# A change to a kernel

A Trainium2 kernel in Tile. Each change is traced through the code before it is run; then its result is given, and at the end why.

## The inputs

From the reference program:

~~~python
D_MODEL = 1024
BATCH = 1
SEQ = 256
DEPTH = 1
D_MIX = 512
N_BRANCH = 3
GLA_HEADS = 4
GLA_DK = 64
GLA_DV = 128
GLA_RANK = 16
GLA_TAU = 16.0
GLA_CHUNK = 64
POOL_WINDOWS = (2, 4, 8, 16)
POOL_GROUPS = 4
POOL_GC = D_MIX // POOL_GROUPS
MOBA_HEADS = 8
MOBA_DH = D_MIX // MOBA_HEADS
MOBA_BLOCK = 256
MOBA_TOPK = 3
MOBA_QBLOCK = 128
D_FF = -(-8 * D_MODEL // (3 * 256)) * 256
EPS = 1e-6
NEG = -1e30
IN_SIZES = (GLA_HEADS * GLA_DK, GLA_HEADS * GLA_DK, GLA_HEADS * GLA_DV, GLA_RANK,
            GLA_HEADS * GLA_DV, D_MIX, D_MIX, D_MIX, D_MIX, N_BRANCH * D_MODEL)
D_IN = sum(IN_SIZES)
D_FF_2 = 2816
HEAD_DIM = 64
NSA_HEADS = 8
NSA_KV_GROUPS = 2
NSA_HPG = NSA_HEADS // NSA_KV_GROUPS
CMP_BLOCK = 32
CMP_STRIDE = 16
CMP_HIDDEN = 256
SEL_BLOCK = 64
SEL_TOP_N = 16
SEL_Q_BLOCK = 64
WINDOW = 512
WIN_Q_BLOCK = 128
FOX_HEADS = 8
FOX_Q_BLOCK = 128
MEM_LEN = 256
MEM_HEADS = 4
MEM_HEAD_DIM = D_MODEL // MEM_HEADS
NUM_BUCKETS = 32
MAX_DISTANCE = 128
RMS_EPS = 1e-6
def setup_inputs(seed=0):
    out = dict(first_inputs(seed))
    for name, value in second_inputs(seed + 1).items():
        if name != "x":
            out[name + "_2"] = value
    return out
def setup_inputs(seed=0):
    import zlib
    import numpy as np
    out = dict(_drawn_inputs(seed))
    spreads = {}
    factors = {'gla_b_g': 2.933,
     'ffn1_norm_2': 8.0,
     'mix_norm_2': 8.0,
     'cmp_pos_k_2': 8.0,
     'cmp_pos_v_2': 3.42,
     'mem_q_norm_2': 8.0,
     'mem_kv_norm_2': 8.0,
     'ffn2_norm_2': 23.991,
     'final_norm_2': 8.378}
    for name, (base, spread) in spreads.items():
        noise = np.random.default_rng([zlib.crc32(name.encode()), seed]).standard_normal(out[name].shape)
        drawn = base * np.exp(spread * noise) if base else spread * noise
        out[name] = __import__('jax').numpy.asarray(drawn.astype(out[name].dtype))
    for name, factor in factors.items():
        out[name] = (out[name] * factor).astype(out[name].dtype)
    return out
~~~

## The kernel

This version passes the check below. Parts that the changes do not touch are left out, as marked.

~~~python
from contextlib import ExitStack
import numpy as np
import concourse.bacc as bacc
import concourse.bass as bass
import concourse.tile as tile
from concourse import mybir
from concourse.bass_utils import run_bass_kernel_spmd
F32 = mybir.dt.float32
F32R = mybir.dt.float32r
U32 = mybir.dt.uint32
AF = mybir.ActivationFunctionType
OP = mybir.AluOpType
AX = mybir.AxisListType
PSUM = bass.MemoryType.PSUM
T = 256
D = 1024
KD = D // 128
# ... lines 18 to 20 left out
WT = 2080
WB = 7
GLA_SLOTS = (128, 1, 2, 4, 8, 16, 32, 64, 129)
NCMP = 15
# ... lines 25 to 30 left out
def shape_constants():
# ... lines 32 to 62 left out
    cols = np.concatenate([np.arange(128), np.arange(256)])[None, :]
# ... lines 64 to 67 left out
    y = np.arange(384)
    ohr = np.zeros((33, 384), f)
    dist = 255 - y
    ohr[t5_bucket(dist), y] = dist >= 0
    ohr[32] = np.where(dist < 0, NEG, 0)
    c["oh_tok"] = ohr
    xx = np.arange(512)
    dist = xx - 256
    ohb = np.zeros((33, 512), f)
    ohb[t5_bucket(dist), xx] = dist >= 0
    ohb[32] = np.where(dist < 0, NEG, 0)
    c["oh_cmp"] = ohb
    tt = (np.arange(2)[None, :, None] * 128 + p[:, None, None])
# ... lines 81 to 86 stand in the diff
    return c
def build(nc, tc, I, out, stop=None, taps=None):
    es = ExitStack()
    with es:
        _build(nc, tc, I, out, es, stop, taps or {})
def _build(nc, tc, I, out, es, stop, taps):
    P = lambda name, bufs=1, **kw: es.enter_context(tc.tile_pool(name=name, bufs=bufs, **kw))
    wp = P("w")
    cp = P("c")
    xp = P("x")
    hp = P("h")
    sm = P("s")
    pacc = P("pacc", space=PSUM)
    psc = P("psc", space=PSUM)
    dp = P("dram", space=bass.MemoryType.DRAM)
    mm = nc.tensor.matmul
    vec, act, pool = nc.vector, nc.scalar, nc.gpsimd
# ... lines 104 to 106 left out
    def dram2(x):
        return x[0] if len(x.shape) == 3 else x
    def bcast(x, n, off=0, parts=128):
        return bass.AP(tensor=x.tensor, offset=x.offset + off, ap=[[0, parts], [1, n]])
    ident = cp.tile([128, 128], F32, name="ident")
    half = cp.tile([128, 1], F32, name="half")
    one = cp.tile([128, 1], F32, name="one")
    vec.memset(half, -0.5)
# ... lines 115 to 132 stand in the diff
            m = na * b
            H = wp.tile([128, WT // 2], F32R, name="wh", tag="wh", bufs=WB)
            L = wp.tile([128, WT // 2], F32R, name="wl", tag="wl", bufs=WB)
            r = raw[:, a0 * b:a0 * b + m]
            views = [(H[:, :m], L[:, :m], r)]
            if pairs:
                hv, lv = [w[:, :m].rearrange("p (a j g d) -> p a j g d", a=na, j=4, g=2) for w in (H, L)]
                rv = r.rearrange("p (a g j d) -> p a g j d", a=na, g=2, j=4)
                views = [(hv[:, :, :, g], lv[:, :, :, g], rv[:, :, g]) for g in range(2)]
            for hv, lv, rv in views:
                act.activation(hv, rv, AF.Copy)
                vec.tensor_tensor(lv, rv, hv.bitcast(F32), op=OP.subtract)
            parts.append((a0, na, H[:, :m].rearrange("p (a b) -> p a b", a=na),
                          L[:, :m].rearrange("p (a b) -> p a b", a=na)))
        return parts
    def wsubs(w, c0, n, K=KD, pairs=False):
        w = dram2(w)
        ks = min(K, WT // n)
        if K % ks:
            ks = K // 2
        v = w.rearrange("(k p) n -> p k n", p=128)
        return [(k0 + a0, na, H, L) for k0 in range(0, K, ks)
                for a0, na, H, L in split(v[:, k0:k0 + ks, c0:c0 + n], ks, n, pairs)]
    def mm3(ps, lh, ll, rh, rl, first, last):
        mm(ps, lh, rh, start=first, stop=False)
        mm(ps, lh, rl, start=False, stop=False)
        mm(ps, ll, rh, start=False, stop=last)
    def acc(n=512):
        return pacc.tile([128, 512], F32, name="acc", tag="acc", bufs=4)
    def tok_half(subs, n, hT, t, off=0):
        ps = acc()
        hH, hL = hT
        tot = sum(s[1] for s in subs)
        ts = slice(t * 128, t * 128 + 128)
        for k0, ks, H, L in subs:
# ... lines 168 to 172 left out
    def tok(w, c0, n, hT, evac, K=KD, subs=None):
        subs = subs or wsubs(w, c0, n, K)
        for t in range(2):
            evac(t, tok_half(subs, n, hT, t))
        return subs
    def stat(subs, sel, hT):
        ps = acc()
        hH, hL = hT
        tot = sum(s[1] for s in subs)
        for k0, ks, H, L in subs:
            for k in range(ks):
                kk = k0 + k
                mm3(ps[:, :256], sel(H[:, k]), sel(L[:, k]), hH[:, kk, :], hL[:, kk, :], kk == 0, kk == tot - 1)
        return ps[:, :256]
    def cols(j):
        return lambda w: w[:, j * 128:j * 128 + 128]
# ... lines 189 to 192 left out
        pool.tensor_tensor(r2, r, half.to_broadcast([128, m]), op=OP.pow)
        return r2
    def hl_from(ps, H, L, scale=None):
        if scale is None:
            act.activation(H, ps, AF.Copy)
            vec.tensor_tensor(L, ps, H.bitcast(F32), op=OP.subtract)
        else:
            act.activation(H, ps, AF.Copy, scale=scale)
            vec.scalar_tensor_tensor(L, ps, scale, H.bitcast(F32), op0=OP.mult, op1=OP.subtract)
    def tp_bank():
        return psc.tile([128, 512], F32, name="tp", tag="tp", bufs=2)
    def transposed(src, t, H, L, k0=0, scale=None):
        n = src.shape[-1] // 128
# ... lines 206 to 215 stand in the diff
    def small_T(ap, n):
        return (ap.tile([128, 4, T], F32R, name="oH", tag="oT", bufs=n),
                ap.tile([128, 4, T], F32R, name="oL", tag="oT", bufs=n))
    def junk(shape, name):
        return sm.tile(shape, F32, name=name, tag="junk", bufs=3)
    def wide(name):
        return hp.tile([128, 2, D], F32, name=name, tag="h8", bufs=4)
    def norm_half(src, nw, t, hT):
        sq = junk([128, D], "sq")
        ss = sm.tile([128, 1], F32, name="ss", tag="ss", bufs=4)
        act.activation(sq, src, AF.Square, accum_out=ss)
        r = rstd_of(ss, D)
        y = junk([128, D], "y")
        vec.scalar_tensor_tensor(y, src, r, nw, op0=OP.mult, op1=OP.mult)
        transposed(y, t, hT[0], hT[1])
    def norm_hT(src, nw):
        hT = hT_tiles()
        for t in range(2):
            norm_half(src[:, t], nw, t, hT)
        return hT
    def post_norm(t, ps, nw):
        ss = sm.tile([128, 2], F32, name="ss2", tag="ss2", bufs=4)
        for c in range(2):
            jk = junk([128, 512], "jk")
            act.activation(jk, ps[c], AF.Square, accum_out=ss[:, c:c + 1])
        s1 = sm.tile([128, 1], F32, name="s1", tag="ss", bufs=4)
        vec.tensor_tensor(s1, ss[:, 0:1], ss[:, 1:2], op=OP.add)
        r = rstd_of(s1, D)
        y = junk([128, D], "py")
        for c in range(2):
            cs = slice(c * 512, c * 512 + 512)
            vec.scalar_tensor_tensor(y[:, cs], ps[c], r, nw[:, cs], op0=OP.mult, op1=OP.mult)
# ... lines 248 to 258 stand in the diff
                H = fp.tile([128, nk, T], F32R, name="pH%d" % c0)
                L = fp.tile([128, nk, T], F32R, name="pL%d" % c0)
                pT.append((H, L))
                sg = wsubs(wg, c0, n)
# ... lines 263 to 281 stand in the diff
            s0 = 0
            for gsz in groups:
                subs = [(2 * s + a0, na, H, L) for s in range(s0, s0 + gsz)
                        for a0, na, H, L in split(v[:, 2 * s:2 * s + 2, :], 2, D)]
                s0 += gsz
                for t in range(2):
                    ts = slice(t * 128, t * 128 + 128)
                    for c in range(2):
                        cs = slice(c * 512, c * 512 + 512)
                        for k0, ks, H, L in subs:
                            for k in range(ks):
                                kk = k0 + k
# ... lines 294 to 299 stand in the diff
        ps = [[None, None], [None, None]]
        subs = [wsubs(w, c * 512, 512) for c in range(2)]
        for c in range(2):
            for t in range(2):
                ps[t][c] = tok_half(subs[c], 512, hT, t)
        for t in range(2):
            post(t, ps[t])
    def add_half(scale):
        def post(t, ps):
            for c in range(2):
                cs = slice(c * 512, c * 512 + 512)
                vec.scalar_tensor_tensor(x[:, t, cs], ps[c], scale, x[:, t, cs], op0=OP.mult, op1=OP.add)
        return post
    def heads_attn(ap, q, k, v, bias, n=8):
        o = [acc(), acc()]
        sums = ap.tile([128, 2, 8], F32, name="sums", tag="sums", bufs=2)
        for h in range(n):
# ... lines 317 to 322 left out
            nm = ap.tile([128, 2], F32, name="nm", tag="nm", bufs=3)
# ... lines 324 to 327 left out
            tp = tp_bank()
# ... lines 329 to 338 left out
            mm(o[1][:, hs], pT[:, 256:384], v(1, h), start=False, stop=True)
        return o, sums
    def log_sigmoid(ap, z, n, tag):
        m = junk([128, 2, n], "lsm")
        vec.scalar_tensor_tensor(m, z, -1.0, z, op0=OP.mult, op1=OP.min)
        act.activation(m, m, AF.Exp)
        act.activation(m, m, AF.Ln, bias=one)
        vec.scalar_tensor_tensor(m, z, 0.0, m, op0=OP.min, op1=OP.subtract)
        return m
    def gated(ap, m, th, y, first):
        if first:
            vec.scalar_tensor_tensor(m, th, 1.0, y, op0=OP.add, op1=OP.mult)
# ... lines 351 to 357 stand in the diff
        with tc.tile_pool(name="b1", bufs=1) as ap, ExitStack() as gs:
            gp = gs.enter_context(tc.tile_pool(name="b1g", bufs=1))
            lev_f = wp.tile([128, WT], F32, name="levf", tag="raw", bufs=3)[:, :9 * 128]
            nc.gpsimd.dma_start(lev_f, I["levels"])
# ... lines 362 to 378 stand in the diff
            ps = stat(sub, cols(0), hT)
            vec.tensor_copy(g1[0:16], ps[0:16])
            z = junk([128, 2, 256], "z")
            for t in range(2):
                ps = psc.tile([128, 512], F32, name="lg", tag="tp", bufs=2)
                mm(ps[:, :256], g1[:, t * 128:t * 128 + 128], wg2, start=True, stop=True)
                act.activation(z[:, t], ps[:, :256], AF.Copy)
            g = log_sigmoid(gp, z, 256, "g")
            gH = gp.tile([128, 2, 256], F32R, name="gH")
            gL = gp.tile([128, 2, 256], F32R, name="gL")
            hl_from(g, gH, gL)
            gq = gp.tile([128, 2, T], F32, name="gq")
            gk = gp.tile([128, 2, T], F32, name="gk")
            sub = wsubs(w_in, 0, 512)
# ... lines 393 to 399 left out
            def ev(t, ps):
                act.activation(gv[:, t], ps, AF.Copy)
            tok(w_in, 512, 512, hT, ev)
            AT = gp.tile([128, 4, 3, 128], F32, name="AT")
            for j in range(2):
                f = wide("f").rearrange("p a (s t) -> p a s t", s=8)
                for t in range(2):
                    for c in range(2):
# ... lines 408 to 411 left out
                        act.activation(f[:, t, c * 4:c * 4 + 4].rearrange("p s t -> p (s t)"), ps, AF.Exp,
                                       scale=1.0 / 16.0)
# ... lines 414 to 419 left out
                for e in range(2):
                    h = 2 * j + e
                    rs = slice(e * 64, e * 64 + 64)
                    dg = psc.tile([128, 512], F32, name="dg", tag="sc", bufs=2)
                    for t in range(2):
                        ts = slice(t * 128, t * 128 + 128)
# ... lines 426 to 430 left out
                    for t in range(2):
                        lp = psc.tile([128, 512], F32, name="lp", tag="sc", bufs=2)
                        for i in range(7):
                            m = 1 << i
                            sl = i + (1 if t == 0 else 0)
                            up = f[rs, t, sl].rearrange("p (b u m) -> p b u m", u=2, m=m)[:, :, 1, :]
                            mm(lp[:, i * 64:i * 64 + 64], kf[rs, t, sl], up, start=True, stop=True)
# ... lines 438 to 442 left out
            sr = gp.tile([128, 2, 512], F32, name="sr")
            def ev(t, ps):
                th = junk([128, 512], "th")
                act.activation(th, ps, AF.Tanh, scale=0.5)
                vec.scalar_tensor_tensor(sr[:, t], th, 1.0, ps, op0=OP.add, op1=OP.mult)
# ... lines 448 to 454 stand in the diff
                    hs = slice(h * 128, h * 128 + 128)
                    if t == 0:
                        mm(o[:, hs], AT[:, h, 0], gv[:, 0, hs], start=True, stop=True)
                    else:
                        mm(o[:, hs], AT[:, h, 2], gv[:, 0, hs], start=True, stop=False)
                        mm(o[:, hs], AT[:, h, 1], gv[:, 1, hs], start=False, stop=True)
                sq = junk([128, 4, 128], "osq")
                act.activation(sq.rearrange("p h d -> p (h d)"), o, AF.Square)
                ss = gp.tile([128, 4], F32, name="gss", tag="gss", bufs=2)
                vec.tensor_reduce(ss, sq, axis=AX.X, op=OP.add)
                r = rstd_of(ss, 128, 4)
                ya = junk([128, 512], "ya")
                for h in range(4):
                    hs = slice(h * 128, h * 128 + 128)
                    vec.scalar_tensor_tensor(ya[:, hs], o[:, hs], r[:, h:h + 1], sr[:, t, hs], op0=OP.mult,
# ... lines 470 to 477 stand in the diff
            nc.gpsimd.dma_start(band, I["band"].rearrange("p (g n) -> p g n", g=4))
            nc.gpsimd.dma_start(pw, I["pool_w"][0].rearrange("g c d -> c g d"))
            psl = bp.tile([128, 4], F32, name="psl")
            with nc.allow_non_contiguous_dma("small vector"):
                nc.gpsimd.dma_start(psl, I["pool_scale"][0].rearrange("(g p) -> p g", p=128))
            u = junk([128, 2, 512], "u")
# ... lines 484 to 490 stand in the diff
                mm(ps[:, 0:256], u[:, 0, cs], band[:, g, 0:256], start=True, stop=False)
                mm(ps[:, 128:256], u[:, 1, cs], band[:, g, 256:384], start=False, stop=True)
                pg = junk([128, 256], "pg")
                vec.tensor_copy(pg, ps[:, 0:256])
                ps2 = psc.tile([128, 512], F32, name="pl2", tag="tp", bufs=2)
                mm(ps2[:, 0:256], pw[:, g], pg, start=True, stop=True)
                hl_from(ps2[:, 0:256], ob[0][:, g], ob[1][:, g], psl[:, g:g + 1])
            mq = bp.tile([128, 4, T], F32, name="mq")
            mk = bp.tile([128, 4, T], F32, name="mk")
            sub = wsubs(w_in, 2064, 512)
            for j in range(4):
                ps = stat(sub, cols(j), hT)
                act.activation(mq[:, j], ps, AF.Copy, scale=0.125)
            sub = wsubs(w_in, 2576, 512)
            for j in range(4):
                ps = stat(sub, cols(j), hT)
                vec.tensor_copy(mk[:, j], ps)
            mv = bp.tile([128, 2, 512], F32, name="mv")
            def ev(t, ps):
                act.activation(mv[:, t], ps, AF.Copy)
            tok(w_in, 3088, 512, hT, ev)
            def bias(h, s, sc):
                vec.scalar_tensor_tensor(s, dist, -(2.0 ** -(h + 1)), sc[:, :384], op0=OP.mult, op1=OP.add)
            rs = lambda h: slice((h % 2) * 64, (h % 2) * 64 + 64)
            o, sums = heads_attn(bp, lambda h: mq[rs(h), h // 2], lambda h: mk[rs(h), h // 2],
# ... lines 516 to 522 stand in the diff
                                  rc[:, t, :, None].to_broadcast([128, 8, 64]), op=OP.mult)
# ... lines 524 to 552 stand in the diff
            nc.gpsimd.dma_start(tb[0:32], I["rel_bias_table_2"])
            oht = junk([33, 384], "oht")
            nc.gpsimd.dma_start(oht, I["oh_tok"])
            ohc = junk([33, 512], "ohc")
            nc.gpsimd.dma_start(ohc, I["oh_cmp"])
            dr = dp.tile([8, 128, 384], F32, name="dr")
            db = dp.tile([8, 512], F32, name="db")
            for oh, n in ((oht, 384), (ohc, 512)):
                ps = tp_bank()
                mm(ps[0:8, :n], tb, oh, start=True, stop=True)
                rr = junk([8, 512], "rr")
                vec.tensor_copy(rr[:, :n], ps[0:8, :n])
                if n == 384:
# ... lines 566 to 572 stand in the diff
            for h in range(8):
                nc.gpsimd.dma_start(bT[h * 15:h * 15 + 15],
                                    bass.AP(tensor=db.tensor, offset=db.offset + h * 512 + 1,
                                            ap=[[16, NCMP], [1, 256]]))
# ... lines 577 to 579 left out
            for t in range(2):
                ps = tp_bank()
                mm(ps[:, 0:120], bT[:, t * 128:t * 128 + 128], flip, start=True, stop=True)
                vec.tensor_copy(bcm[:, t], ps[:, 0:120])
            cmask = bp.tile([128, 2, NCMP], F32, name="cmask")
            nc.gpsimd.dma_start(cmask, I["cmp_mask"].rearrange("p (t c) -> p t c", t=2))
            chead = bp.tile([120, 8], F32, name="chead")
            nc.gpsimd.dma_start(chead, I["cmp_head"])
            crep = bp.tile([NCMP, 120], F32, name="crep")
# ... lines 589 to 595 stand in the diff
                ps = stat(sub, cols(j), hT)
                pv = ps.rearrange("p (t r) -> p r t", r=2)
                vec.tensor_copy(kv2[0:64, 0], pv[0:64, 0])
                act.activation(tmp[0:64, 1], pv[0:64, 1], AF.Copy)
                act.activation(tmp[64:128, 0], pv[64:128, 0], AF.Copy)
                vec.tensor_copy(kv2[64:128, 1], pv[64:128, 1])
                nc.gpsimd.dma_start(kv2[64:128, 0], tmp[0:64, 1])
                nc.gpsimd.dma_start(kv2[0:64, 1], tmp[64:128, 0])
# ... lines 604 to 615 stand in the diff
            sub = wsubs(w, 0, 512, pairs=True)
            for j in range(4):
                ps = stat(sub, cols(j), hT)
                act.activation(qn[:, j], ps, AF.Copy, scale=0.125)
            sub = wsubs(w, 896, 408)
            kw_ = bp.tile([128, T], F32, name="kw_")
            vec.tensor_copy(kw_, stat(sub, cols(1), hT))
            vsw = bp.tile([128, 2, 384], F32, name="vsw")
            gth = bp.tile([128, 2, 24], F32, name="gth")
            def ev(t, ps):
                act.activation(vsw[:, t], ps[:, 0:384], AF.Copy)
                act.activation(gth[:, t], ps[:, 384:408], AF.Tanh, scale=0.5)
# ... lines 628 to 649 stand in the diff
                vec.tensor_tensor(h3, hx, hx, op=OP.mult)
                vec.tensor_scalar(h3, h3, 0.044715, 1.0, op0=OP.mult, op1=OP.add)
                vec.tensor_tensor(h3, h3, hx, op=OP.mult)
                act.activation(h3, h3, AF.Tanh, scale=float(np.sqrt(2.0 / np.pi)))
                vec.tensor_scalar(hx, hx, 0.5, None, op0=OP.mult)
                vec.scalar_tensor_tensor(hid.rearrange("p m g c -> p m (g c)"), h3, 1.0, hx, op0=OP.add, op1=OP.mult)
                ps = tp_bank()
                for g in range(2):
                    for m in range(2):
                        if nm == "k":
                            mm(ps[g * 64:g * 64 + 64, 0:NCMP], w2[:, m], hid[:, m, g], start=m == 0, stop=m == 1)
# ... lines 661 to 675 left out
            on = bp.tile([128, 2, 512], F32, name="on")
            h8 = lambda a: a.rearrange("p (h d) -> p h d", h=8)
            def combine(i, t, o, sums, first):
# ... lines 679 to 686 left out
                else:
                    tmp = junk([128, 512], "ctmp")
                    vec.tensor_tensor(h8(tmp), h8(o), fb, op=OP.mult)
                    pool.tensor_tensor(on[:, t], on[:, t], tmp, op=OP.add)
            for t in range(2):
                ts = slice(t * 128, t * 128 + 128)
# ... lines 693 to 709 left out
                tp = tp_bank()
# ... lines 711 to 714 left out
                mm(o, pcT, vbd.rearrange("p g j d -> p (g j d)"), start=True, stop=True)
                combine(0, t, o, sums, True)
                tap("cmp%d" % t, on[:, t])
            def bias(h, s, sc):
                vec.tensor_tensor(s[:, 0:128], sc[:, 0:128], Tz[:, h, 128:256], op=OP.add)
                vec.tensor_tensor(s[:, 128:384], sc[:, 128:384], Tz[:, h], op=OP.add)
            for i, (kk, v0) in enumerate(((ks_, 0), (kw_, 256))):
                o, sums = heads_attn(bp, lambda h: qn[grow(h), h % 4], lambda h: kk[grow(h)],
                                     lambda s, h: vsw[:, s, v0 + (h // 4) * 64:v0 + (h // 4) * 64 + 64], bias)
                for t in range(2):
                    combine(1 + i, t, o[t], sums[:, t], False)
            oa = small_T(ap, 4)
# ... lines 727 to 732 stand in the diff
            nc.gpsimd.dma_start(tri, I["tri"])
            causal = bp.tile([128, 128], F32, name="causal")
            nc.gpsimd.dma_start(causal, I["causal"])
            bfg = bp.tile([128, 8], F32, name="bfg")
            nc.gpsimd.dma_start(bfg, bcast(I["mix_b_forget_2"], 8))
            qf = bp.tile([128, 4, T], F32, name="qf")
            kf = bp.tile([128, 4, T], F32, name="kf2")
            vf = bp.tile([128, 2, 512], F32, name="vf")
            fz = bp.tile([128, 2, 8], F32, name="fz")
            sub = wsubs(w, 2328 + 260, 260)
            def ev(t, ps):
                act.activation(vf[:, t, 260:512], ps[:, 0:252], AF.Copy)
                vec.tensor_tensor(fz[:, t], ps[:, 252:260], bfg, op=OP.add)
# ... lines 746 to 766 left out
            def ev(t, ps):
                act.activation(vf[:, t, 0:260], ps[:, 0:260], AF.Copy)
            tok(w, 2328, 260, hT, ev)
            sub = wsubs(w, 1304, 512)
            for j in range(4):
                act.activation(qf[:, j], stat(sub, cols(j), hT), AF.Copy, scale=0.125)
            sub = wsubs(w, 1816, 512)
            for j in range(4):
                vec.tensor_copy(kf[:, j], stat(sub, cols(j), hT))
            def bias(h, s, sc):
                vec.scalar_tensor_tensor(s[:, 0:128], sc[:, 0:128], ct[:, 0, h:h + 1], fb[:, h, 0:128], op0=OP.add,
                                         op1=OP.add)
                vec.scalar_tensor_tensor(s[:, 128:384], sc[:, 128:384], ct[:, 1, h:h + 1], fb[:, h, 128:384],
                                         op0=OP.add, op1=OP.add)
            rs = lambda h: slice((h % 2) * 64, (h % 2) * 64 + 64)
            o, sums = heads_attn(bp, lambda h: qf[rs(h), h // 2], lambda h: kf[rs(h), h // 2],
                                 lambda s, h: vf[:, s, h * 64:h * 64 + 64], bias)
            rc = bp.tile([128, 2, 8], F32, name="rc2")
            vec.reciprocal(rc, sums)
            ob = small_T(ap, 4)
            for t in range(2):
                ym = junk([128, 512], "ym")
# ... lines 789 to 802 stand in the diff
                    def ev(t, ps):
                        gated(bp, mixed[:, t, c * 512:c * 512 + 512], ths[b, c][:, t], ps, b == 0)
                    tok(I[wn], c * 512, 512, oT, ev, K=4)
            mT = hT_tiles()
# ... lines 807 to 827 stand in the diff
                sub = wsubs(I["mem_w_q_2"], c * 512, 512)
                for j in range(4):
                    act.activation(qT[:, c * 4 + j], stat(sub, cols(j), hT), AF.Copy, scale=1.0 / 16.0)
            oT = hT_tiles()
            for h in range(4):
                sc = psc.tile([128, 512], F32, name="msc", tag="sc", bufs=2)
                sums = ap.tile([128, 2], F32, name="msum", tag="msum", bufs=2)
                nm = ap.tile([128, 2], F32, name="mnm", tag="mnm", bufs=2)
                p = ap.tile([128, 2, 256], F32, name="mp", tag="mp", bufs=2)
                for t in range(2):
                    ts = slice(t * 128, t * 128 + 128)
# ... lines 839 to 847 left out
                tp = tp_bank()
# ... lines 849 to 862 left out
    def final():
        nw = norm_w(I["final_norm_2"])
        for t in range(2):
            sq = junk([128, D], "sq")
            ss = sm.tile([128, 1], F32, name="ss", tag="ss", bufs=4)
            act.activation(sq, x[:, t], AF.Square, accum_out=ss)
            r = rstd_of(ss, D)
            y = junk([128, D], "y")
            vec.scalar_tensor_tensor(y, x[:, t], r, nw, op0=OP.mult, op1=OP.mult)
            nc.sync.dma_start(out[0, t * 128:t * 128 + 128], y)
    def dump():
        nc.sync.dma_start(out[0].rearrange("(h p) d -> p h d", p=128), x)
    block1_mixer()
    if stop == "mix1":
# ... lines 877 to 886 stand in the diff
    if stop == "mix2":
        return dump()
# ... lines 889 to 895 stand in the diff
    "w_branch_b", "w_branch_c", "w_out", "norm_mix_post", "norm_ffn_pre", "ffn_w_gate", "ffn_w_up", "ffn_w_down",
    "norm_ffn_post", "mem_2", "rel_bias_table_2", "ffn1_norm_2", "ffn1_w_gate_2", "ffn1_w_up_2", "ffn1_w_down_2",
    "mix_norm_2", "mix_w_in_2", "mix_b_forget_2", "cmp_pos_k_2", "cmp_pos_v_2", "cmp_k_w1_2", "cmp_k_w2_2",
    "cmp_v_w1_2", "cmp_v_w2_2", "w_up_nsa_2", "w_up_fox_2", "mix_w_out_2", "mem_q_norm_2", "mem_kv_norm_2",
    "mem_w_q_2", "mem_w_kv_2", "mem_w_o_2", "ffn2_norm_2", "ffn2_w_gate_2", "ffn2_w_up_2", "ffn2_w_down_2",
    "final_norm_2",
]
def kernel(**inputs):
    nc = bacc.Bacc("TRN2", target_bir_lowering=False, num_devices=1)
    arrays = {n: np.ascontiguousarray(inputs[n]) for n in _INS}
    arrays.update(shape_constants())
    I = {n: nc.dram_tensor("in_" + n, a.shape, mybir.dt.from_np(a.dtype), kind="ExternalInput").ap()
# ... lines 908 to 913 left out
~~~

## The check

Each version is built for the chip and then run in the instruction-level simulator with its race detector on. The run must end, and the outputs must be finite and agree with the reference within bounds. A version can fail by a data race, a semaphore race, a deadlock, NaN or inf, wrong values, a read of memory that it has not written, or a refusal by the build. The simulator fills memory that was never written with NaN and refuses most reads of bytes that still belong to an earlier tile. Tile gives a tile its slot at its first write; tiles of one tag take their slots in the order in which the code first writes them, while other ready work may be reordered; a deadlock over slots is found when the kernel is built. The race detector takes semaphore waits and drains, with what follows from them, as order. Queue order serves between TensorE's matmuls and transposes, except in the row-tile case below; on another engine it does not order a compute instruction's write after an earlier compute instruction's read, whatever the distance. It also counts as data races, when nothing orders them, two engines on one PSUM bank and 32-partition quadrant, reads included; two matmuls from different row tiles of one tiling mode into one bank and quadrant; and two Pool instructions in which different Q7 cores both read or both write the same 16 partitions, the cores being counted from each operand's start partition. A wait on an engine's compute instruction covers its earlier compute instructions. Most reads of SBUF or PSUM bytes last written under another tensor's name are refused, padding included.

## Change 1, to the kernel above

~~~diff
--- before.py
+++ after.py
@@ -81,6 +81,8 @@
     c["cmp_mask"] = (tt >= np.arange(NCMP)[None, None, :] * 16 + 31).astype(f).reshape(128, 2 * NCMP)
     hc = np.arange(8 * NCMP)
     c["cmp_head"] = (hc[:, None] // NCMP == np.arange(8)[None, :]).astype(f)
+    blk = np.arange(128)
+    c["cmp_sum"] = ((blk[:, None] % 32 == np.arange(32)[None, :]) & (blk[:, None] % 32 < 30)).astype(f)
     c["cmp_flip"] = ((hc[:, None] // NCMP == hc[None, :] // NCMP)
                      & (hc[:, None] % NCMP == NCMP - 1 - hc[None, :] % NCMP)).astype(f)
     c["cmp_rep"] = (np.arange(NCMP)[:, None] == hc[None, :] % NCMP).astype(f)
@@ -115,18 +117,24 @@
     vec.memset(one, 1.0)
     x = xp.tile([128, 2, D], F32, name="x")
     xin = I["x"][0].rearrange("(h p) d -> p h d", p=128)
-    nc.scalar.dma_start(x[:, 0], xin[:, 0])
-    nc.gpsimd.dma_start(x[:, 1], xin[:, 1])
-    def norm_w(src):
+    for t in range(2):
+        nc.sync.dma_start(x[:, t], xin[:, t])
+    def norm_w(src, eng=nc.gpsimd):
         t = sm.tile([128, D], F32, name="nw", tag="nw", bufs=2)
-        nc.gpsimd.dma_start(t, bcast(src, D))
+        eng.dma_start(t, bcast(src, D))
         return t
-    nw0 = norm_w(I["norm_mix_pre"])
-    nc.gpsimd.dma_start(ident, I["ident"])
+    nw0 = norm_w(I["norm_mix_pre"], nc.scalar)
+    nc.scalar.dma_start(ident, I["ident"])
     def split(src, a, b, pairs=False):
         n = a * b
         raw = wp.tile([128, WT], F32, name="raw", tag="raw", bufs=3)
-        nc.sync.dma_start(raw[:, :n].rearrange("p (a b) -> p a b", a=a), src)
+        rv = raw[:, :n].rearrange("p (a b) -> p a b", a=a)
+        if isinstance(src, list):
+            w = b // len(src)
+            for i, one_src in enumerate(src):
+                nc.sync.dma_start(rv[:, :, i * w:i * w + w], one_src)
+        else:
+            nc.sync.dma_start(rv, src)
         parts = []
         na = a if n <= WT // 2 else a // 2
         for a0 in range(0, a, na):
@@ -206,10 +214,12 @@
         for g in range(0, n, 4):
             tp = tp_bank()
             for k in range(4):
-                nc.tensor.transpose(tp[:, k * 128:k * 128 + 128], src[:, (g + k) * 128:(g + k + 1) * 128], ident)
+                last = nc.tensor.transpose(tp[:, k * 128:k * 128 + 128], src[:, (g + k) * 128:(g + k + 1) * 128],
+                                           ident)
             ts = slice(t * 128, t * 128 + 128)
             hl_from(tp.rearrange("p (k t) -> p k t", k=4), H[:, k0 + g:k0 + g + 4, ts], L[:, k0 + g:k0 + g + 4, ts],
                     scale)
+        return last
     def hT_tiles(k=KD):
         return (hp.tile([128, k, T], F32R, name="hH", tag="h8", bufs=4),
                 hp.tile([128, k, T], F32R, name="hL", tag="h8", bufs=4))
@@ -248,11 +258,17 @@
         for c in range(2):
             cs = slice(c * 512, c * 512 + 512)
             vec.tensor_tensor(x[:, t, cs], x[:, t, cs], y[:, cs], op=OP.add)
-    def ffn(src, nw, wg, wu, wd, post, then):
+    def ffn(src, nw, wg, wu, wd, post, fill=None):
         hT = norm_hT(src, nw)
         KF = FF // 128
         with tc.tile_pool(name="ffn", bufs=1) as fp:
+            if fill:
+                fill(fp)
             pT = []
+            late = []
+            def flush():
+                while late:
+                    late.pop(0)()
             for c0 in range(0, FF, 512):
                 n = min(512, FF - c0)
                 nk = n // 128
@@ -263,19 +279,22 @@
                 gs = []
                 for t in range(2):
                     ps = tok_half(sg, n, hT, t)
+                    flush()
                     g = fp.tile([128, 512], F32, name="g", tag="g", bufs=4)
                     act.activation(g[:, :n], ps[:, :n], AF.Silu)
                     gs.append(g)
                 su = wsubs(wu, c0, n)
                 for t in range(2):
                     ps = tok_half(su, n, hT, t)
-                    g = gs[t]
-                    vec.tensor_tensor(g[:, :n], g[:, :n], ps[:, :n], op=OP.mult)
-                    tp = tp_bank()
-                    for k in range(nk):
-                        nc.tensor.transpose(tp[:, k * 128:k * 128 + 128], g[:, k * 128:k * 128 + 128], ident)
-                    ts = slice(t * 128, t * 128 + 128)
-                    hl_from(tp[:, :n].rearrange("p (k t) -> p k t", k=nk), H[:, :, ts], L[:, :, ts])
+                    flush()
+                    vec.tensor_tensor(gs[t][:, :n], gs[t][:, :n], ps[:, :n], op=OP.mult)
+                    def tail(g=gs[t], t=t, n=n, nk=nk, H=H, L=L):
+                        tp = tp_bank()
+                        for k in range(nk):
+                            nc.tensor.transpose(tp[:, k * 128:k * 128 + 128], g[:, k * 128:k * 128 + 128], ident)
+                        ts = slice(t * 128, t * 128 + 128)
+                        hl_from(tp[:, :n].rearrange("p (k t) -> p k t", k=nk), H[:, :, ts], L[:, :, ts])
+                    late.append(tail)
             v = dram2(wd).rearrange("(k p) n -> p k n", p=128)
             accs = [[acc(), acc()] for t in range(2)]
             groups = [1] * 7 + [2, 2]
@@ -294,6 +313,7 @@
                                 pH, pL = pT[kk // 4]
                                 mm3(accs[t][c], pH[:, kk % 4, ts], pL[:, kk % 4, ts], H[:, k, cs], L[:, k, cs],
                                     kk == 0, kk == KF - 1)
+                    flush()
             for t in range(2):
                 post(t, accs[t])
     def out_proj(w, hT, post):
@@ -351,7 +371,7 @@
         else:
             tmp = junk([128, 512], "gtmp")
             vec.scalar_tensor_tensor(tmp, th, 1.0, y, op0=OP.add, op1=OP.mult)
-            pool.tensor_tensor(m, m, tmp, op=OP.add)
+            return pool.tensor_tensor(m, m, tmp, op=OP.add)
     def block1_mixer():
         hT = norm_hT(x, nw0)
         w_in = I["w_in"]
@@ -362,17 +382,15 @@
             lev = gp.tile([128, 9 * 128], F32R, name="lev")
             lmask = gp.tile([128, 7, 64], F32, name="lmask")
             nc.gpsimd.dma_start(lmask, I["level_mask"].rearrange("p (l n) -> p l n", l=7))
-            wg2 = ap.tile([33, 256], F32, name="wg2")
+            wg2 = gp.tile([33, 256], F32, name="wg2")
             vec.memset(wg2, 0.0)
             nc.gpsimd.dma_start(wg2[0:16], I["gla_w_g2"][0])
             nc.gpsimd.dma_start(wg2[32:33], I["gla_b_g"])
-            g1 = ap.tile([33, T], F32, name="g1")
+            g1 = gp.tile([33, T], F32, name="g1")
             vec.memset(g1, 0.0)
             vec.memset(g1[32:33], 1.0)
-            gnw = ap.tile([128, 128], F32, name="gnw")
+            gnw = gp.tile([128, 128], F32, name="gnw")
             nc.gpsimd.dma_start(gnw, bcast(I["gla_norm"], 128))
-            dist = ap.tile([128, 384], F32, name="dist")
-            nc.gpsimd.dma_start(dist, I["dist"])
             act.activation(lev, lev_f, AF.Copy)
             pool.tensor_scalar(gnw, gnw, 0.5, None, op0=OP.mult)
             sub = wsubs(w_in, 1024, 128)
@@ -448,7 +466,7 @@
                 srv = sr[:, t].rearrange("p (h d) -> p h d", h=4)
                 pool.tensor_tensor(srv, srv, gnw[:, None, :].to_broadcast([128, 4, 128]), op=OP.mult)
             tok(w_in, 1040, 512, hT, ev)
-            oa = small_T(ap, 6)
+            oa = small_T(ap, 2)
             for t in range(2):
                 o = acc()
                 for h in range(4):
@@ -470,8 +488,19 @@
                                              op1=OP.mult)
                 transposed(ya, t, oa[0], oa[1])
                 tap("gla%d" % t, ya)
+            ths = {}
+            def gates(bs, c):
+                for b in bs:
+                    th = ap.tile([128, 2, 512], F32, name="gth%d%d" % (b, c), tag="gth", bufs=4)
+                    ths[b, c] = th
+                    def ev(t, ps):
+                        act.activation(th[:, t], ps, AF.Tanh, scale=0.5)
+                    tok(w_in, 3600 + b * D + c * 512, 512, hT, ev)
+            gates([1, 0, 2], 0)
             gs.close()
             bp = gs.enter_context(tc.tile_pool(name="b1m", bufs=1))
+            dist = bp.tile([128, 384], F32, name="dist")
+            nc.gpsimd.dma_start(dist, I["dist"])
             braw = wp.tile([128, WT], F32, name="band", tag="raw", bufs=3)
             band = braw[:, :1536].rearrange("p (g n) -> p g n", g=4)
             pw = braw[:, 1536:2048].rearrange("p (g n) -> p g n", g=4)
@@ -484,7 +513,7 @@
             def ev(t, ps):
                 act.activation(u[:, t], ps, AF.Copy)
             tok(w_in, 1552, 512, hT, ev)
-            ob = small_T(ap, 6)
+            ob = small_T(bp, 4)
             for g in range(4):
                 cs = slice(g * 128, g * 128 + 128)
                 ps = psc.tile([128, 512], F32, name="pl", tag="tp", bufs=2)
@@ -516,7 +545,7 @@
                                  lambda s, h: mv[:, s, h * 64:h * 64 + 64], bias)
             rc = bp.tile([128, 2, 8], F32, name="rc")
             vec.reciprocal(rc, sums)
-            oc = small_T(ap, 6)
+            oc = small_T(bp, 4)
             for t in range(2):
                 ym = junk([128, 512], "ym")
                 vec.tensor_tensor(ym.rearrange("p (h d) -> p h d", h=8), o[t].rearrange("p (h d) -> p h d", h=8),
@@ -524,29 +553,28 @@
                 transposed(ym, t, oc[0], oc[1])
                 tap("moba%d" % t, ym)
             mixed = wide("mixed")
+            last_add = []
+            gates([0, 1, 2], 1)
             for c in range(2):
-                ths = {}
-                for b in range(3):
-                    th = bp.tile([128, 2, 512], F32, name="gth%d%d" % (b, c), tag="gth", bufs=4)
-                    ths[b] = th
+                for b, wn, oT in ((1, "w_branch_b", ob), (0, "w_branch_a", oa), (2, "w_branch_c", oc)):
+                    th = ths[b, c]
                     def ev(t, ps):
-                        act.activation(th[:, t], ps, AF.Tanh, scale=0.5)
-                    tok(w_in, 3600 + b * D + c * 512, 512, hT, ev)
-                for b, (wn, oT) in enumerate((("w_branch_b", ob), ("w_branch_a", oa), ("w_branch_c", oc))):
-                    gi = (1, 0, 2)[b]
-                    def ev(t, ps):
-                        gated(bp, mixed[:, t, c * 512:c * 512 + 512], ths[gi][:, t], ps, b == 0)
+                        last_add.append(gated(bp, mixed[:, t, c * 512:c * 512 + 512], th[:, t], ps, b == 1))
                     tok(I[wn], c * 512, 512, oT, ev, K=4)
             mT = hT_tiles()
             for t in range(2):
-                transposed(mixed[:, t], t, mT[0], mT[1], scale=0.5)
+                last = transposed(mixed[:, t], t, mT[0], mT[1], scale=0.5)
                 tap("mixed%d" % t, mixed[:, t])
+            with tc.issue_after(last.ins), tc.issue_after(last_add[-1].ins):
+                mem_norm()
             nw = norm_w(I["norm_mix_post"])
             out_proj(I["w_out"], mT, lambda t, ps: post_norm(t, ps, nw))
     def block2_mixer():
         hT = norm_hT(x, norm_w(I["mix_norm_2"]))
         w = I["mix_w_in_2"]
         with tc.tile_pool(name="b2", bufs=1) as ap, ExitStack() as gs:
+            with tc.tile_pool(name="b2v", bufs=1) as vp:
+                mem_v(vp)
             bp = gs.enter_context(tc.tile_pool(name="b2n", bufs=1))
             tb = bp.tile([33, 8], F32, name="tb")
             vec.memset(tb, 1.0)
@@ -566,7 +594,7 @@
                     nc.gpsimd.dma_start(dr, rr[:, None, :n].to_broadcast([8, 128, n]))
                 else:
                     nc.gpsimd.dma_start(db, rr)
-            Tz = bp.tile([128, 8, 256], F32, name="Tz")
+            Tz = wide("Tz").rearrange("p a (b n) -> p (a b) n", n=256)
             nc.gpsimd.dma_start(Tz, bass.AP(tensor=dr.tensor, offset=dr.offset + 127,
                                             ap=[[383, 128], [128 * 384, 8], [1, 256]]))
             bT = junk([120, 256], "bT")
@@ -589,7 +617,11 @@
             nc.gpsimd.dma_start(crep, I["cmp_rep"])
             kvs = {}
             sub = wsubs(w, 512, 384)
-            xq = {}
+            sel = bp.tile([128, 32], F32, name="sel")
+            nc.gpsimd.dma_start(sel, I["cmp_sum"])
+            X = hp.tile([128, 16, 128], F32R, name="X", tag="h8", bufs=4)
+            act.activation(X.rearrange("p i (a n) -> p i a n", n=32)[:, :, :, 30:32],
+                           sel[:, 0:1, None, None].to_broadcast([128, 16, 4, 2]), AF.Copy, scale=0.0)
             for j, nm in enumerate(("k", "v")):
                 kv2 = bp.tile([128, 2, 128], F32, name="kv2" + nm)
                 tmp = junk([128, 2, 128], "kvt" + nm)
@@ -604,12 +636,15 @@
                 pos = bp.tile([128, 16], F32, name="pos" + nm)
                 with nc.allow_non_contiguous_dma("small table"):
                     nc.gpsimd.dma_start(pos, I["cmp_pos_%s_2" % nm][0].rearrange("(i r) d -> (r d) i", r=2))
-                xk = bp.tile([128, 16, 2, NCMP], F32, name="xk" + nm)
+                xk = bp.tile([128, 16, 2, NCMP], F32, name="xk", tag="xk", bufs=1)
                 for g in range(2):
                     src = bass.AP(tensor=kv2.tensor, offset=kv2[:, g].offset,
                                   ap=[list(kv2.ap[0]), [1, 16], [8, NCMP]])
                     vec.tensor_tensor(xk[:, :, g], src, pos[:, :, None].to_broadcast([128, 16, NCMP]), op=OP.add)
-                xq[nm] = xk
+                e0 = 64 if nm == "v" else 0
+                xkf = xk.rearrange("p i g c -> p i (g c)")
+                act.activation(X[:, :, e0:e0 + 30], xkf, AF.Copy)
+                vec.tensor_tensor(X[:, :, e0 + 32:e0 + 62], xkf, X[:, :, e0:e0 + 30].bitcast(F32), op=OP.subtract)
             ks_ = bp.tile([128, T], F32, name="ks_")
             vec.tensor_copy(ks_, stat(sub, cols(2), hT))
             qn = bp.tile([128, 4, T], F32, name="qn")
@@ -628,22 +663,25 @@
             tok(w, 896, 408, hT, ev, subs=sub)
             kc = bp.tile([128, NCMP], F32, name="kc")
             vc = bp.tile([NCMP, 128], F32, name="vc")
-            for nm in ("k", "v"):
+            w1 = [dram2(I["cmp_%s_w1_2" % nm]).rearrange("(i p) n -> p i n", p=128) for nm in ("k", "v")]
+            hps = acc()
+            for i0 in range(0, 16, 4):
+                for k0, ks, H, L in split([w[:, i0:i0 + 4] for w in w1], 4, 512):
+                    for k in range(ks):
+                        i = i0 + k0 + k
+                        mm(hps, X[:, i], H[:, k], start=i == 0, stop=False)
+                        mm(hps, X[:, i], L[:, k], start=False, stop=i == 15)
+            hsb = junk([128, 512], "hsb")
+            act.activation(hsb, hps, AF.Copy)
+            for n, nm in enumerate(("k", "v")):
                 hid = bp.tile([128, 2, 2, NCMP], F32, name="hid", tag="hid", bufs=2)
-                w1 = dram2(I["cmp_%s_w1_2" % nm]).rearrange("(i p) n -> p i n", p=128)
-                raws = []
-                for i0 in (0, 8):
-                    raw = wp.tile([128, WT], F32, name="raw1", tag="raw", bufs=3)
-                    rv = raw[:, :2048].rearrange("p (a b) -> p a b", a=8)
-                    nc.sync.dma_start(rv, w1[:, i0:i0 + 8])
-                    raws.append(rv)
                 w2 = bp.tile([128, 2, 64], F32, name="w2", tag="w2", bufs=2)
                 nc.gpsimd.dma_start(w2, dram2(I["cmp_%s_w2_2" % nm]).rearrange("(k p) n -> p k n", p=128))
                 ps = tp_bank()
+                rs = slice(n * 64, n * 64 + 64)
                 for m in range(2):
-                    for i in range(16):
-                        mm(ps[:, m * 32:m * 32 + 30], raws[i // 8][:, i % 8, m * 128:m * 128 + 128],
-                           xq[nm][:, i].rearrange("p g c -> p (g c)"), start=i == 0, stop=i == 15)
+                    c0 = n * 256 + m * 128
+                    mm(ps[:, m * 32:m * 32 + 32], hsb[rs, c0:c0 + 128], sel[rs], start=True, stop=True)
                 hx = bp.tile([128, 2, 30], F32, name="hx", tag="hx", bufs=2)
                 vec.tensor_copy(hx, ps[:, 0:64].rearrange("p (m n) -> p m n", m=2)[:, :, 0:30])
                 h3 = bp.tile([128, 2, 30], F32, name="h3", tag="hx3", bufs=2)
@@ -727,6 +765,14 @@
             for t in range(2):
                 transposed(on[:, t], t, oa[0], oa[1])
                 tap("nsa%d" % t, on[:, t])
+            ths = {}
+            for b in range(2):
+                for c in range(2):
+                    th = ap.tile([128, 2, 512], F32, name="g2th%d%d" % (b, c), tag="gth", bufs=4)
+                    ths[b, c] = th
+                    def ev(t, ps):
+                        act.activation(th[:, t], ps, AF.Tanh, scale=0.5)
+                    tok(w, 2848 + b * D + c * 512, 512, hT, ev)
             gs.close()
             bp = gs.enter_context(tc.tile_pool(name="b2f", bufs=1))
             tri = bp.tile([128, 256], F32, name="tri")
@@ -789,14 +835,6 @@
                 vec.tensor_tensor(h8(ym), h8(o[t]), rc[:, t, :, None].to_broadcast([128, 8, 64]), op=OP.mult)
                 transposed(ym, t, ob[0], ob[1])
                 tap("fox%d" % t, ym)
-            ths = {}
-            for b in range(2):
-                for c in range(2):
-                    th = bp.tile([128, 2, 512], F32, name="g2th%d%d" % (b, c), tag="gth", bufs=4)
-                    ths[b, c] = th
-                    def ev(t, ps):
-                        act.activation(th[:, t], ps, AF.Tanh, scale=0.5)
-                    tok(w, 2848 + b * D + c * 512, 512, hT, ev)
             mixed = wide("mixed")
             for b, (wn, oT) in enumerate((("w_up_nsa_2", oa), ("w_up_fox_2", ob))):
                 for c in range(2):
@@ -807,21 +845,37 @@
             for t in range(2):
                 transposed(mixed[:, t], t, mT[0], mT[1], scale=0.5)
             out_proj(I["mix_w_out_2"], mT, add_half(1.0))
+    mkv = dp.tile([128, 2, 8, T], F32, name="mkv")
+    mnT = []
+    def mem_norm():
+        nw = norm_w(I["mem_kv_norm_2"])
+        mnT.extend(hT_tiles())
+        for t in range(2):
+            mt = junk([128, D], "memx")
+            nc.gpsimd.dma_start(mt, I["mem_2"][0, t * 128:t * 128 + 128])
+            norm_half(mt, nw, t, mnT)
+    def mem_k(c):
+        def fill(fp):
+            for u in range(2):
+                sub = wsubs(I["mem_w_kv_2"], c * 512 + u * 256, 256)
+                for j in range(2):
+                    sp = fp.tile([128, T], F32, name="sp", tag="sp", bufs=2)
+                    act.activation(sp, stat(sub, cols(j), mnT), AF.Copy)
+                    nc.gpsimd.dma_start(mkv[:, 0, c * 4 + u * 2 + j], sp)
+        return fill
+    def mem_v(fp):
+        for u in range(4):
+            def ev(t, ps):
+                sp = fp.tile([128, T], F32, name="sp", tag="sp", bufs=2)
+                act.activation(sp, ps[:, :T], AF.Copy)
+                nc.gpsimd.dma_start(mkv[:, 1, t * 4 + u], sp)
+            tok(I["mem_w_kv_2"], D + u * 256, 256, mnT, ev)
     def mem_attn():
         with tc.tile_pool(name="mem", bufs=1) as ap:
-            mt = ap.tile([128, 2, D], F32, name="memx")
-            nc.gpsimd.dma_start(mt, I["mem_2"][0].rearrange("(h p) d -> p h d", p=128))
-            mnT = norm_hT(mt, norm_w(I["mem_kv_norm_2"]))
-            kT = ap.tile([128, 8, T], F32, name="mkT")
-            for c in range(2):
-                sub = wsubs(I["mem_w_kv_2"], c * 512, 512)
-                for j in range(4):
-                    act.activation(kT[:, c * 4 + j], stat(sub, cols(j), mnT), AF.Copy)
-            v = ap.tile([128, 2, D], F32, name="mv2")
-            for c in range(2):
-                def ev(t, ps):
-                    act.activation(v[:, t, c * 512:c * 512 + 512], ps, AF.Copy)
-                tok(I["mem_w_kv_2"], D + c * 512, 512, mnT, ev)
+            kv = ap.tile([128, 2, 8, T], F32, name="mkvs")
+            nc.gpsimd.dma_start(kv, mkv)
+            kT = kv[:, 0]
+            v = kv[:, 1].rearrange("p (t k) d -> p t (k d)", t=2)
             hT = norm_hT(x, norm_w(I["mem_q_norm_2"]))
             qT = ap.tile([128, 8, T], F32, name="mqT")
             for c in range(2):
@@ -877,10 +931,10 @@
         return dump()
     nwp = norm_w(I["norm_ffn_post"])
     ffn(x, norm_w(I["norm_ffn_pre"]), I["ffn_w_gate"], I["ffn_w_up"], I["ffn_w_down"],
-        lambda t, ps: post_norm(t, ps, nwp), None)
+        lambda t, ps: post_norm(t, ps, nwp), mem_k(0))
     if stop == "ffn":
         return dump()
-    ffn(x, norm_w(I["ffn1_norm_2"]), I["ffn1_w_gate_2"], I["ffn1_w_up_2"], I["ffn1_w_down_2"], add_half(0.5), None)
+    ffn(x, norm_w(I["ffn1_norm_2"]), I["ffn1_w_gate_2"], I["ffn1_w_up_2"], I["ffn1_w_down_2"], add_half(0.5), mem_k(1))
     if stop == "ffn1":
         return dump()
     block2_mixer()
@@ -889,7 +943,7 @@
     mem_attn()
     if stop == "mem":
         return dump()
-    ffn(x, norm_w(I["ffn2_norm_2"]), I["ffn2_w_gate_2"], I["ffn2_w_up_2"], I["ffn2_w_down_2"], add_half(0.5), None)
+    ffn(x, norm_w(I["ffn2_norm_2"]), I["ffn2_w_gate_2"], I["ffn2_w_up_2"], I["ffn2_w_down_2"], add_half(0.5))
     final()
 _INS = [
     "x", "norm_mix_pre", "w_in", "gla_w_g2", "gla_b_g", "gla_norm", "pool_w", "pool_scale", "w_branch_a",
~~~

### Trace

1. Hunks in order:
 - `cmp_sum` is a new [128,32] constant.
 - `x` loads move to sync. `norm_w` gets an engine argument. `split` accepts a list of sources.
 - `transposed` returns `last`.
 - `ffn` gains `fill` and a deferred `tail` with `flush`.
 - `gated` returns the Pool add.
 - Block 1: `wg2`, `g1`, `gnw` move to `gp` and `dist` to `bp`. `small_T` counts go 6 to 2 in `ap`, and 4 in `bp`. `gates` is new, on tag "gth" in `ap` with bufs=4. The mixing loop is changed. `mem_norm` is called under `issue_after`.
 - Block 2: `mem_v` is added, `Tz` and `X` go on tag "h8", `xk` has one slot, the compression MLP goes through `hps`/`hsb`/`sel`, and the gates move earlier.
 - Memory: `mkv` is staged in DRAM. `mem_k` and `mem_v` are new, and the three ffn calls are changed.

2. Loads. `nc.sync.dma_start(x[:, t], xin[:, t])` writes two disjoint halves, and `norm_half` reads each under the name `x`. `norm_w(..., nc.scalar)` is a plain DMA from ACT, which the Trainium skill's DMA page allows. This closes.

3. `split` with a list: b=512 and len 2 give w=256. The two DMAs fill columns 0:256 and 256:512 of each of 4 rows. n=2048 exceeds 1040, so na=2 and m=1024, which fits a 1040-wide tile. Each `w[:, i0:i0 + 4]` is [128,4,256], matching its destination. This closes.

4. `ffn` tail. Does a deferred transpose read the wrong tile? `def tail(g=gs[t], t=t, n=n, nk=nk, H=H, L=L)` binds values. Tag "g" has four slots. At most one tail is pending when the next `tok_half` ends, because `flush()` follows each one. The last chunk's t=1 tail is flushed in the first down group, after t=0, c=0 and 1, which reads kk 0..1. That chunk serves kk 20 and 21 in `pT[5]`, read only in the last group of two. All of `pT[5]` is written by then. The four `accs` do not need `tp`, which has its own tag. This closes.

5. "h8", 4 slots. At the end of block 1, `hT` takes 2 and `mixed` 1. After the gates `hT` is free, `mT` takes 2, and `mnT` takes the spare one and then the slot of `mixed`, whose readers are the transposes traced before. Both ffns hold `mnT` 2 plus `hT` 2 = 4. In block 2 `mem_v` is the last reader of `mnT`. Then come `Tz` 8 KiB and `X` 16*128*4 = 8 KiB, giving `hT`+`Tz`+`X` = 4. `X` ends at `hps` and `Tz` at `heads_attn`, before `mixed`. This closes.

6. "gth" in block 1, `bufs=4`. The tiles are first written in this order:
 - `gates([1, 0, 2], 0)` writes gth10, gth00, gth20 in slots 0, 1, 2.
 - `gates([0, 1, 2], 1)` writes gth01 in slot 3, then gth11, then gth21.
 Six tiles share four slots. Question: is any of the first four released before gth11 is first written? The only readers are `gated(bp, ..., th[:, t], ps, b == 1)` in the `for c in range(2)` loop, traced after `gates([0, 1, 2], 1)`. The earliest release is gth10, after both t of b=1, c=0.

7. Could the scheduler run that mixing step first, leaving the tanh of gth11 to wait? The mixing step needs `ps` from `tok(I[wn], c * 512, 512, oT, ev, K=4)`, which is an `acc()` tile. Tag "acc" has `bufs=4`, with first writes in code order. By hand:
 - gth01: acc a0, a1, both drained into slot 3 and released.
 - gth11: acc a2 (t=0), a3 (t=1). The draining `act.activation(th[:, t], ps, AF.Tanh, scale=0.5)` at t=0 is the first write of gth11 and has no slot.
 - gth21: acc a4, a5. Its tanh is behind gth11 in the same tag.
 - `w_branch_b`, c=0, t=0: acc a6. All four slots hold a2..a5, none of them drained.
 So a6 waits for the tanh of a2; that tanh waits for the release of gth10; that release waits for `gated` on a6 and a7. The cycle is closed.

8. Can anything break it? Both "o" tiles of the attention are acc tiles released by `ym`; at best they leave all four slots to a2..a5, which is the count used. The weight tags "raw", "wh" and "wl" only add waits. A different tile order within a tag is not available. In the old code `ths` was filled per c with three tiles, and c=0 was consumed before c=1 wrote. The present order holds six at once. The cycle holds on every schedule.

9. The block 2 gates: four tiles on tag "gth" in `ap`, bufs=4, all read later. 4 fit 4. The same suspicion closes there on `for b in range(2)` by `for c in range(2)`.

10. `issue_after`: `last_add` receives None for b=1, but the last entry is b=2, c=1, t=1, the returned Pool add. `last` is a PE transpose. `mem_norm`'s junk tiles come in threes (memx, sq, y) on 3 slots, and memx of t=1 takes a slot already released. No further cycle appears.

11. Compression. `X` columns e0..e0+29 hold the high part and e0+32..e0+61 the low part. Columns 30:32 of each 32 are zeroed by a scaled copy of `sel`, whose DMA precedes it. All 128 columns are therefore written before `mm(hps, X[:, i], ...)`. The `sel` rows p%32<30 sum high and low. `hsb[rs]` and `sel[rs]` both start at partition 0 or 64. Each output region of 32 columns is a complete single matmul, so starts in one bank harm nothing. Values agree.

12. `mkv`: `mem_k` writes index [0, 0..7] and `mem_v` writes [1, t*4+u]. `v` reads "(t k) d" with k=u and d=256, which matches columns u*256. All 16 are written before `nc.gpsimd.dma_start(kv, mkv)`, and Tile tracks the DRAM tile.

13. Space. Block 1 `ap` gains 16384 bytes for gth and loses 16384 for oT; `bp` does the reverse. Totals for the rest lie in left-out lines.

14. Weighing. The sole fault is the six gate tiles on four slots, joined to four acc tiles awaiting evacuation. It does not depend on timing, and the scheduler should meet it while the kernel is built, before any simulated instruction. The forecast is a deadlock over "gth" and "acc" slots in `block1_mixer`.

Verdict before the run: it deadlocks (chance of passing: 4 in 100).

### Result

The version deadlocked.

~~~text
DeadlockException: Deadlock detected!
Tile gth11_1646 (needed by I-1692, InstActivation from kernel.py::497) is waiting for a slot of tag 'gth' of pool 'b1' (bufs=4); all of that tag's slots are held by gth00_804, gth01_1573, gth10_731, gth20_877.
Tile acc_1802 (needed by I-1803, InstMatmult from kernel.py::165) is waiting for a slot of tag 'acc' (without tag= or offset=, a tile's tag is its name) of pool 'pacc' (bufs=4); all of that tag's slots are held by acc_1667, acc_1693, acc_1740, acc_1766.
Tile wh_1920 (needed by I-1922, InstActivation from kernel.py::151) is waiting for a slot of tag 'wh' (without tag= or offset=, a tile's tag is its name) of pool 'w' (bufs=7); all of that tag's slots are held by wh_1794, wh_1798, wh_1832, wh_1836, wh_1874, wh_1878, wh_1916.
Tile raw_2122 (needed by I-2123, InstDMACopy from kernel.py::137) is waiting for a slot of tag 'raw' (without tag= or offset=, a tile's tag is its name) of pool 'w' (bufs=3); all of that tag's slots are held by raw_1914, raw_1952, raw_1994.
If the tiles on a line above must be live at the same time, raise bufs= for their tag or give some of them another tag.
  line 964, in kernel: with tile.TileContext(nc) as tc:
~~~

## Trying a fix

Steps 6 and 7 found this: gth11_1646 waits for the four "gth" slots held by gth10, gth00, gth20 and gth01, while acc_1802 waits for four undrained "acc" tiles. The "wh" and "raw" lines are further waits. The last two gates must follow the c=0 mixing.

~~~diff
--- before.py
+++ after.py
@@ -555,6 +555,8 @@
             mixed = wide("mixed")
             last_add = []
-            gates([0, 1, 2], 1)
+            gates([0], 1)
             for c in range(2):
+                if c:
+                    gates([1, 2], 1)
                 for b, wn, oT in ((1, "w_branch_b", ob), (0, "w_branch_a", oa), (2, "w_branch_c", oc)):
                     th = ths[b, c]
~~~

Four gate tiles precede the c=0 mixing and fill the four slots. The mixing then needs no further gate, reads gth10, gth00 and gth20, and frees three slots for gth11 and gth21. No pool grows. On "h8", hT stays live longer beside mixed, three of four slots, and is free before mT needs its second. The remaining risk is a fault the deadlock hid, such as a race around mem_norm. Chance of passing: 82 in 100.

The patched version passed the check.

The run confirms that the cycle is gone and that it hid no second fault for the check; the patched version was not run on a chip. The patch cures the fault. It gives up having gth11 and gth21 ahead of the c=0 mixing. The try's "must follow the c=0 mixing" is too strong: releasing gth10 is enough for gth11, and one more release for gth21. By the count of tiles, `bufs=6` on "gth" would also remove the wait if the pool has space; that was not run.

## Why change 1 failed

The deciding rule is that a tile waits at its first write for a slot of its tag, and that tiles of one tag are first written in code order. It comes from the check's statement, so no reordering lets the mixing's accumulators overtake those of the gates. In the earlier kernel each c wrote three gate tiles on the four slots and traced their readers before the next c, so every further tile had a release ahead of it.

On a chip. The build stops while the instructions are being ordered, so no program exists and nothing reaches a chip.

The trace in hindsight. Steps 6 to 8 decided the case and hold. The message confirms them, and shows "wh" and "raw" full, the tags that step 8 treated as added waits. The patched version passes with the lines of steps 4, 5, 10, 11 and 12 kept, which settles their doubts for the check. Step 13 left the space total open on left-out lines, and the patched version builds.

To carry over. When producers are hoisted ahead of their consumers, count the tiles of the tag first written before the first release against `bufs`. Then check whether that release needs a slot of another tag, such as the PSUM accumulators, that the stalled producers already hold.
